# A change to a kernel

A Trainium2 kernel in Tile. Each change is traced through the code before it is run; then its result is given, and at the end why.

## The inputs

From the reference program:

~~~python
D_MODEL = 1024
BATCH = 1
SEQ = 1024
DEPTH = 2
ATTN_HEADS = 8
ATTN_KV_HEADS = 2
ATTN_HEAD_DIM = D_MODEL // ATTN_HEADS
ATTN_WIDTH = ATTN_HEADS * ATTN_HEAD_DIM
ATTN_KV_WIDTH = ATTN_KV_HEADS * ATTN_HEAD_DIM
ATTN_ROT_DIM = ATTN_HEAD_DIM // 4
IDX_HEADS = 8
IDX_DIM = 64
IDX_ROT_DIM = IDX_DIM // 4
INDEX_TOPK = 256
Q_BLOCK = 128
ROPE_THETA = 500000.0
GDN_HEADS = 8
GDN_DK = 128
GDN_DV = 128
GDN_QK_WIDTH = GDN_HEADS * GDN_DK
GDN_WIDTH = GDN_HEADS * GDN_DV
GDN_QKV_WIDTH = 2 * GDN_QK_WIDTH + GDN_WIDTH
CONV_K = 4
CHUNK = 64
N_BRANCH = 2
NORM_EPS = 1e-6
IN_SPLITS = [
    ATTN_WIDTH,
    ATTN_KV_WIDTH,
    ATTN_KV_WIDTH,
    ATTN_WIDTH,
    IDX_HEADS * IDX_DIM,
    IDX_DIM,
    IDX_HEADS,
    GDN_QKV_WIDTH,
    GDN_WIDTH,
    GDN_HEADS,
    GDN_HEADS,
    N_BRANCH * D_MODEL,
]
IN_COLS = sum(IN_SPLITS)
IN_SPLIT_IDX = [sum(IN_SPLITS[:i + 1]) for i in range(len(IN_SPLITS) - 1)]
kernel_name = "hybrid_dsa_gated_deltanet_parallel"
def setup_inputs(seed: int = 0) -> dict:
    key = jax.random.key(seed)
    ks = jax.random.split(key, 12)
    x = jax.random.normal(ks[0], (BATCH, SEQ, D_MODEL), jnp.float32)
    positions = jnp.broadcast_to(jnp.arange(SEQ, dtype=jnp.int32), (BATCH, SEQ))
    norm_gain = 1.0 + 0.02 * jax.random.normal(ks[1], (DEPTH, D_MODEL), jnp.float32)
    w_in = jax.random.normal(ks[2], (DEPTH, D_MODEL, IN_COLS), jnp.float32) * D_MODEL ** -0.5
    conv_w = jax.random.normal(ks[3], (DEPTH, CONV_K, GDN_QKV_WIDTH), jnp.float32) * CONV_K ** -0.5
    a_log = jnp.log(jax.random.uniform(ks[4], (DEPTH, GDN_HEADS), jnp.float32, 1.0, 16.0))
    dt = jnp.exp(jax.random.uniform(ks[5], (DEPTH, GDN_HEADS), jnp.float32,
                                    math.log(1e-3), math.log(1e-1)))
    dt_bias = dt + jnp.log(-jnp.expm1(-dt))
    gdn_norm_gain = 1.0 + 0.02 * jax.random.normal(ks[6], (DEPTH, GDN_DV), jnp.float32)
    idx_k_gain = 1.0 + 0.02 * jax.random.normal(ks[7], (DEPTH, IDX_DIM), jnp.float32)
    w_out = jax.random.normal(ks[8], (DEPTH, D_MODEL, D_MODEL), jnp.float32) * D_MODEL ** -0.5
    final_gain = 1.0 + 0.02 * jax.random.normal(ks[9], (D_MODEL,), jnp.float32)
    return {"x": x, "positions": positions, "norm_gain": norm_gain, "w_in": w_in,
            "conv_w": conv_w, "a_log": a_log, "dt_bias": dt_bias,
            "gdn_norm_gain": gdn_norm_gain, "idx_k_gain": idx_k_gain,
            "w_out": w_out, "final_gain": final_gain}
def setup_inputs(seed=0):
    import zlib
    import numpy as np
    out = dict(_drawn_inputs(seed))
    spreads = {}
    factors = {'norm_gain': 3.334, 'gdn_norm_gain': 6.059, 'idx_k_gain': 8.0, 'final_gain': 2.848}
    for name, (base, spread) in spreads.items():
        noise = np.random.default_rng([zlib.crc32(name.encode()), seed]).standard_normal(out[name].shape)
        drawn = base * np.exp(spread * noise) if base else spread * noise
        out[name] = __import__('jax').numpy.asarray(drawn.astype(out[name].dtype))
    for name, factor in factors.items():
        out[name] = (out[name] * factor).astype(out[name].dtype)
    return out
~~~

## The kernel

This version passes the check below. Parts that the changes do not touch are left out, as marked.

~~~python
import itertools
import math
from contextlib import ExitStack, contextmanager
import numpy as np
import concourse.bass as bass
import concourse.tile as tile
from concourse import mybir
from concourse._compat import with_exitstack
import concourse._compat as _compat
def _warn_once_fixed(msg, *args, **kwargs):
    kwargs.pop("level", None)
_compat.warn_once_per_call_stack = _warn_once_fixed
# ... lines 13 to 27 left out
P = 128
S = 1024
D = 1024
T = S // P
KT = D // P
HEADS = 8
KVH = 2
GROUP = HEADS // KVH
IDXH = 8
IDXD = 64
ROT = 16
TOPK = 256
EPS = 1e-6
THETA = 500000.0
C_Q, C_K, C_V, C_ZA, C_IDX, C_QKVB, C_ZB, C_BETA, C_GA, C_GB = (
    0, 1024, 1280, 1536, 2560, 3144, 6216, 7240, 7256, 8280)
IDXW = 600
BIG = 3.0e38
MASKED = -1.0e30
SEL = list(range(TOPK // P, T))
SEL_STAGES = [([5], [4, 3, 2]), ([7], [6])]
# ... lines 49 to 56 stand in the diff
AHEAD, PLANNED, BEHIND = 1000, 2000, -10
AT_DECAYS, AT_EXP, AT_KEYS, AT_QUERIES, AT_PRODUCTS, AT_ROW, AT_DECAYED, AT_VALUES = (
    76, (126, 130, 134, 138), (100, 106), (142, 147), (151, 155, 159, 163), 152, 184, (204, 210))
AT_SECOND, AT_PAIRS, AT_CHUNKS, AT_NORMS, AT_OUTPUTS = 38, 342, 374, 537, (546, 552)
AT_SQUARES, AT_SUMS, AT_ROOTS, AT_GAINS, AT_SCALED = 187, (458, 537), 550, (541, 545), (610, 616)
STEP_PAIRS, STEP_CHUNKS = 6, 7
LATE_KEYS, LATE_ROW = 32, 8
def instead(stack, then):
    stack.close()
    then()
    yield 0.0
def ap(t, offset, dims):
    return bass.AP(tensor=t.tensor, offset=t.offset + offset, ap=dims)
def interleave(gens):
    gens = list(gens)
    while gens:
        for g in list(gens):
            try:
                yield next(g)
            except StopIteration:
                gens.remove(g)
class Trunk:
    def __init__(self, ctx, tc, args):
# ... lines 80 to 83 left out
        self.const = ctx.enter_context(tc.tile_pool(name="const", bufs=1))
        self.dram = ctx.enter_context(tc.tile_pool(name="scratch", bufs=1, space=DRAM))
# ... lines 86 to 94 left out
        self.plan, self.count, self.act_last = [], 0, None
        ctx.enter_context(self.banks(acc=(1, 2), tr=(1, 2)))
    @contextmanager
    def banks(self, **tags):
        with self.tc.tile_pool(name="psum", bufs=1, space=PSUM) as pool:
# ... lines 100 to 103 left out
    def bank(self, tag):
        if tag == "acc" and "more" in self.tags:
            self.turn = (self.turn + 1) % 3
            tag = "more" if self.turn == 0 else tag
        pool, n, bufs = self.tags[tag]
        return pool.tile([P, 512 * n], F32, name=tag, bufs=bufs)
    def tr(self):
        return self.bank("tr")
    def rsqrt(self, v, n, y=None, rows=P):
        nc = self.nc
        if y is None:
            y = self.small.tile([P, n], F32, name="rs_y")[:rows]
        t = self.small.tile([P, n], F32, name="rs_t")[:rows]
# ... lines 117 to 134 left out
    def split(self, hi, lo, src, eng=None):
        self.split_hi = self.nc.scalar.copy(hi, src).ins
        self.split_lo = (eng or self.nc.vector).tensor_sub(lo, src, hi.bitcast(F32)).ins
    def identity(self):
        nc = self.nc
        self.ident = self.const.tile([P, P], F32, name="ident")
        nc.gpsimd.memset(self.ident, 0.0)
        nc.gpsimd.affine_select(self.ident, self.ident, pattern=[[-1, P]], compare_op=OP.not_equal, fill=1.0,
                                base=0, channel_multiplier=1)
    def warm_up(self):
        pt = self.tr()
        for _ in range(WARM):
            self.nc.tensor.matmul(pt, self.ident, self.ident[:, None, :].to_broadcast([P, 4, P]), start=True, stop=True)
    def constants(self, first):
# ... lines 149 to 174 left out
        nc.vector.tensor_add(self.quads, self.ident[:, 0:32], self.ident[:, 32:64])
        for q in (2, 3):
            nc.vector.tensor_add(self.quads, self.quads, self.ident[:, 32 * q:32 * q + 32])
        nc.vector.tensor_scalar(self.quads, self.quads, 1.0 / P, None, op0=OP.mult)
        self.feat, self.ig, self.nexpa, self.dtb = [], [], [], []
        for l in range(self.depth):
            rows = first.tile([P, P], F32, name="rows", bufs=2)
            nc.sync.dma_start(out=rows[0:96], in_=self.conv_w[l].rearrange("j (t c) -> (j t) c", c=P))
            nc.sync.dma_start(out=rows[96:97], in_=self.gdn_gain[l][None, :])
            pt = self.tr()
            nc.tensor.transpose(pt[:, :97], rows[:97], self.ident[:97, :97])
# ... lines 186 to 200 left out
    def rope_tables(self):
# ... lines 202 to 209 left out
        with self.tc.tile_pool(name="rope", bufs=1) as w:
# ... lines 211 to 215 left out
            for i, f in enumerate(freqs):
# ... lines 217 to 235 left out
            self.turned_tables = self.dram.tile([2, P, S], F32, name="turned")
            for i, a in enumerate((self.cos, self.sin)):
                rep = w.tile([P, T, 8, 16], F32, name="rep", bufs=2)
                nc.gpsimd.tensor_copy(rep, a[:, :, None, 0:16].to_broadcast([P, T, 8, 16]))
                tab = w.tile([P, S], F32, name="tab", bufs=2)
                for half in range(2):
                    pt = self.tr()
                    for t in range(4):
                        nc.tensor.transpose(pt[:, t * P:(t + 1) * P],
                                            rep[:, 4 * half + t].rearrange("p h f -> p (h f)"), self.ident)
# ... lines 246 to 249 left out
    def rope(self, pool, v, tok, which, heads, eng=None):
        eng = eng or self.nc.vector
        sl, half = which
        nt = tok.stop - tok.start
        shape = [P, nt, heads, half]
# ... lines 255 to 265 left out
    def squared(self, pool, xs, ts):
        ssq = self.small.tile([P, len(ts)], F32, name="n_ssq", bufs=4)
        for i, t in enumerate(ts):
# ... lines 269 to 279 left out
    def placed(self, hn, ht, t, half):
        pt = self.tr()
        for k in range(4):
            kk = 4 * half + k
            self.nc.tensor.transpose(pt[:, k * P:(k + 1) * P], hn[:, kk * P:(kk + 1) * P], self.ident)
        ks = slice(4 * half, 4 * half + 4)
        cs = slice(t * P, (t + 1) * P)
        self.split(ht[0][:, ks, cs], ht[1][:, ks, cs], pt.rearrange("p (k t) -> p k t", k=4))
    def make_h(self, pool, xs, gain, ht, ts, behind=None):
        with self.tc.issue_after(behind) if behind else ExitStack():
            ssq = self.squared(pool, xs, ts)
        rstd = self.inverse_root(ssq, len(ts))
        for i, t in enumerate(ts):
# ... lines 293 to 295 left out
    def in_order(self, steps):
        last, bb = {}, self.nc.cur_bb.bb
        for step in steps:
            n = len(bb.instructions)
            with ExitStack() as ctx:
                for i in last.values():
                    ctx.enter_context(self.tc.issue_after(i))
# ... lines 303 to 306 left out
    def first_tokens(self, p, ip, src, gain, ht, first):
        nc, w, ws = self.nc, self.w_in[0], first[0]
        xs = [p.tile([P, D], F32, name="x", bufs=T) for _ in range(T)]
        raw = ip.tile([P, T, IDXW], F32, name="idx_raw")
        def load(t):
            nc.sync.dma_start(out=xs[t], in_=src[t * P:(t + 1) * P])
        load(0)
        self.row(gain, self.norm_gain[0])
        load(1)
        for g in range(2):
            ks, rows = slice(4 * g, 4 * g + 4), w[4 * g * P:4 * (g + 1) * P]
            for o, c0, n in ((0, C_IDX + 300, 284), (284, C_BETA, 16)):
                nc.sync.dma_start(out=raw[:, ks, o:o + n], in_=rows[:, c0:c0 + n].rearrange("(k p) c -> p k c", p=P))
        for t in range(2, T):
            load(t)
# ... lines 322 to 332 left out
        def weight(k):
            hi, lo = (self.wp.tile([P, 512], F32R, name=n, bufs=KT) for n in ("w_hi", "w_lo"))
            self.split(hi[:, :300], lo[:, :300], raw[:, k, :300], nc.gpsimd if k % 2 else None)
            ws.append((hi, lo))
        order = [(square, 0), (root, 0), (norm, 0), (square, 1), (root, 1), (turn, 0, 0), (weight, 0), (turn, 0, 1),
                 *[(weight, k) for k in range(1, KT)], (norm, 1), (square, 2), (root, 2), (turn, 1, 0), (turn, 1, 1),
                 (norm, 2), (square, 3), (root, 3), (turn, 2, 0), (turn, 2, 1), (norm, 3)]
        self.in_order([lambda f=f: f[0](*f[1:]) for f in order])
        cast, self.settled = self.split_hi, self.split_lo
        for half in range(2):
            turn(3, half)
        for ts in ([4, 5], [6, 7]):
            self.make_h(p, xs, gain, ht, ts, cast)
    def tick(self, mm):
# ... lines 347 to 349 left out
        with self.tc.issue_after(mm.ins):
# ... lines 351 to 358 left out
    def planned(self, mm=None):
        while True:
            due = [x for x in self.plan if mm is None or x[0] <= self.count]
            if not due:
                return
            first = min(due, key=lambda x: x[:2])
            self.plan.remove(first)
            with ExitStack() as ctx:
                if mm is not None:
                    ctx.enter_context(self.tc.issue_after(mm))
                    ctx.enter_context(self.tc.issue_after(self.act_last))
                ctx.enter_context(self.tc.high_priority(offset=PLANNED))
                first[2]()
    def w_tiles(self, srcs, n):
        nc, pool = self.nc, self.wp
        raw = pool.tile([P, 512], F32, name="w_raw", bufs=3)
        for o, w, a in srcs:
            if isinstance(o, tuple):
                dst = raw.rearrange("p (k c) -> p k c", k=4)[:, o[0], o[1]:o[1] + w]
                if len(a.shape) == 3 and not isinstance(o[0], slice):
                    dst = dst.rearrange("p (h f) -> p h f", h=a.shape[1])
                nc.sync.dma_start(out=dst, in_=a)
                continue
            dst = raw[:, o:o + w]
            if len(a.shape) == 3:
                dst = dst.rearrange("p (k c) -> p k c", k=a.shape[1])
            nc.sync.dma_start(out=dst, in_=a)
        hi = pool.tile([P, 512], F32R, name="w_hi", bufs=KT)
        lo = pool.tile([P, 512], F32R, name="w_lo", bufs=KT)
        self.split(hi[:, :n], lo[:, :n], raw[:, :n])
        return hi, lo
    def token_weights(self, w, pieces, now=True):
        def tiles():
            for k in range(KT):
                srcs, o = [], 0
                for c0, width in pieces:
                    srcs.append((o, width, w[k * P:(k + 1) * P, c0:c0 + width]))
                    o += width
                yield self.w_tiles(srcs, o)
        ws, gen = [], tiles()
# ... lines 399 to 405 stand in the diff
        if then:
            order.sort(key=lambda x: (x[0], x[1]) if x[0] < T - 2 else (T - 2, x[1] + LAG * (x[0] == T - 1)))
# ... lines 408 to 421 stand in the diff
            if k % 4 == 3:
                self.tick(mm)
    def feat_weights(self, w, c0):
        return list(self.feat_tiles(w, c0))
    def feat_tiles(self, w, c0):
        for g in range(2):
            src = w[4 * g * P:4 * (g + 1) * P, c0:c0 + P].rearrange("(k p) c -> p k c", p=P)
            yield self.w_tiles([(0, 512, src)], 512)
    def query_tiles(self, w, j):
        half = ROT
        for g in range(2):
            rows = w[4 * g * P:4 * (g + 1) * P]
            srcs = []
            if j < 6:
                o = 0
                while o < P:
                    h, d = divmod(j * P + o, P - 2 * half)
                    n = min(P - o, P - 2 * half - d)
                    c0 = C_Q + h * P + 2 * half + d
                    srcs.append(((slice(0, 4), o), n, rows[:, c0:c0 + n].rearrange("(k p) c -> p k c", p=P)))
                    o += n
            else:
                c0 = half * (j - 6)
                for k in range(4):
                    src = rows[k * P:(k + 1) * P, C_Q:C_Q + D].rearrange("p (h d) -> p h d", d=P)
                    srcs.append(((k, 0), P, src[:, :, c0:c0 + half]))
            yield self.w_tiles(srcs, 512)
    def proj_feat(self, ws, half, act, evac, tag="acc"):
        hs = slice(half * 512, half * 512 + 512)
        acc = self.bank(tag if isinstance(tag, str) else next(tag))[:, :512]
        for k in range(KT):
            cs = slice((k % 4) * P, (k % 4 + 1) * P)
            for i, (a, b) in enumerate(((0, 0), (0, 1), (1, 0))):
                mm = self.nc.tensor.matmul(acc, ws[k // 4][a][:, cs], act[b][:, k, hs], start=k == 0 and i == 0,
                                           stop=k == KT - 1 and i == 2)
                self.count += 1
                if not (k == KT - 1 and i == 2):
                    self.planned(mm.ins)
            if k == KT // 2 - 1:
                self.tick(mm)
        evac(hs, acc)
        self.planned(mm.ins)
        self.tick(mm)
    def token_phase(self, l, ip, ht, first):
# ... lines 466 to 468 left out
        self.ya = dr.tile([HEADS, P, S], F32, name="ya_gate")
        self.q1, self.q2 = (dr.tile([P, S], F32, name=n) for n in ("q_first", "q_second"))
        self.q3 = dr.tile([6 * P, S], F32, name="q_rest")
        self.ks = dr.tile([S, 256], F32, name="ks")
        self.vs = dr.tile([S, 256], F32, name="vs")
        self.masks = {t: dr.tile([P, (t + 1) * P], BF16, name=f"mask{t}") for t in SEL}
        raw = ip.tile([P, T, IDXW], F32, name="idx_raw")
        copy = lambda t, a, o: nc.scalar.copy(raw[:, t, o:o + 300], a)
        def evac(t, a):
            st = ip.tile([P, 512], F32, name="stage", bufs=3)
            nc.scalar.copy(st, a)
            rows = slice(t * P, (t + 1) * P)
            v = st[:, :KVH * P].rearrange("p (o h d) -> p o h d", o=1, d=P)
            self.rope(ip, v, slice(t, t + 1), self.rope_a, KVH, nc.gpsimd)
            nc.gpsimd.dma_start(out=self.ks[rows], in_=st[:, :256])
            nc.gpsimd.dma_start(out=self.vs[rows], in_=st[:, 256:])
        kv = self.token_weights(w, [(C_K, 512)], False)
        second = self.token_weights(w, [(C_IDX, 300)], False)
        self.proj_tokens(first, ht, lambda t, a: copy(t, a, 300), then=second)
        if l == 0:
            with tc.tile_pool(name="rows", bufs=1) as p, tc.issue_after(self.settled):
                self.constants(p)
        self.proj_tokens(second, ht, lambda t, a: copy(t, a, 0), SEL[0], then=kv, lead=True)
        with tc.tile_pool(name="decay", bufs=1) as p:
            self.decays(l, p, raw)
        with tc.tile_pool(name="sel", bufs=1) as p, self.banks(wide=(2, 2)), ExitStack() as scoring:
            ps = scoring.enter_context(tc.tile_pool(name="tok", bufs=1))
            scores = {t: p.tile([P, (t + 1) * P], F32, name=f"scores{t}") for t in SEL}
            select = interleave([self.select(p, i, scores, *st) for i, st in enumerate(SEL_STAGES)])
# ... lines 498 to 500 left out
            self.beside = itertools.chain(self.index_scores(l, ps, raw, scores), instead(scoring, signs), select)
            turns = itertools.cycle(("acc", "wide"))
            def tags():
                while True:
                    yield next(turns) if self.scored else "acc"
# ... lines 506 to 509 left out
            self.proj_tokens(kv, ht, evac, tag=lambda t: next(tag), then=ahead)
            ahead = ahead[0]
            pair = lambda: ahead.extend([next(tiles), next(tiles)])
            def plain(j):
                def evac(hs, acc):
                    st = ip.tile([P, 512], F32, name="stage", bufs=3)
                    nc.scalar.copy(st, acc)
                    nc.gpsimd.dma_start(out=self.q3[j * P:(j + 1) * P, hs], in_=st)
                return evac
            def query(j, evac):
                for half in range(2):
                    self.proj_feat(ahead[2 * j:2 * j + 2], half, ht, evac, tag)
                    if half == 0 and j:
                        pair()
# ... lines 524 to 526 left out
            with tc.tile_pool(name="turn", bufs=1) as tp:
                tables = [tp.tile([P, S], F32, name=n) for n in ("cos_t", "sin_t")]
                for i in range(2):
                    nc.gpsimd.dma_start(out=tables[i], in_=self.turned_tables[i])
                xs = [tp.tile([P, S], F32, name=n) for n in ("x1", "x2")]
                for i in range(2):
                    query(6 + i, lambda hs, acc, i=i: nc.scalar.copy(xs[i][:, hs], acc))
                for half in range(2):
                    hs = slice(512 * half, 512 * half + 512)
                    (x1, x2), (co, si) = ([a[:, hs] for a in b] for b in (xs, tables))
# ... lines 537 to 544 left out
                    g.dma_start(out=self.q1[:, hs], in_=x1)
                    g.dma_start(out=self.q2[:, hs], in_=x2)
            pair()
# ... lines 548 to 550 left out
            for f in range(GATES[0]):
                self.gate_a(l, ht, f, turns, f + 1 if 1 <= f < GATES[0] - 1 else None)
# ... lines 553 to 556 left out
    def decays(self, l, p, raw):
# ... lines 558 to 562 left out
        nc.scalar.activation(self.beta, raw[:, :, 584:592], AF.Exp, scale=-1.0)
# ... lines 564 to 566 left out
        nc.vector.tensor_add(z, raw[:, :, 592:600], self.dtb[l][:, None, :].to_broadcast(shape))
# ... lines 568 to 584 left out
        pt = self.tr()
        for i, m in enumerate((self.tri_in, self.tri_out, self.tri_mid, self.ones)):
# ... lines 587 to 593 left out
        pr = self.tr()
        gh = by_head.rearrange("p h t -> p (h t)")
        nc.tensor.matmul(pr[:64, :P], gh, self.tri_mid, start=True, stop=True)
        nc.tensor.matmul(pr[:64, P:2 * P], gh, self.tri_in, start=True, stop=True)
        row = p.tile([64, 2, P], F32, name="row")
        nc.vector.tensor_copy(row[:, 0], pr[:64, :P])
        nc.scalar.activation(row[:, 1], pr[:64, P:2 * P], AF.Exp)
        self.rows = self.dram.tile([2, 8, S], F32, name="rows")
        nc.sync.dma_start(out=self.rows.rearrange("a h (t c) -> (h t) a c", c=P), in_=row)
    def index_scores(self, l, p, raw, scores):
# ... lines 604 to 606 left out
        nc.vector.tensor_scalar(wi, raw[:, :, 576:584], IDXH ** -0.5 * IDXD ** -0.5, None, op0=OP.mult)
# ... lines 608 to 610 left out
        kr = raw[:, :, 512:576]
# ... lines 612 to 621 left out
        kh = p.tile([P, S], F32R, name="k_hi")
        kl = p.tile([P, S], F32R, name="k_lo")
        for half in range(2):
            pt = self.tr()
            for i in range(4):
                nc.tensor.transpose(pt[:, i * P:(i + 1) * P], kn2[:, 4 * half + i].rearrange("p a d -> p (a d)"),
                                    self.ident)
            hs = slice(512 * half, 512 * half + 512)
            self.split(kh[:, hs], kl[:, hs], pt)
        t0 = SEL[0]
        def rotated(ts):
            q4 = raw[:, ts, 0:512].rearrange("p t (h d) -> p t h d", d=IDXD)
            self.rope(p, q4, ts, self.rope_i, IDXH)
        rotated(slice(t0, t0 + 1))
        def queries(t):
            qh, ql = (p.tile([P, IDXH // 2, P], F32R, name=nm, bufs=2) for nm in ("qi_hi", "qi_lo"))
            pt = self.tr()
            for i in range(IDXH // 2):
                nc.tensor.transpose(pt[:, i * P:(i + 1) * P], raw[:, t, i * P:(i + 1) * P], self.ident)
            self.split(*(a.rearrange("p h t -> p (h t)") for a in (qh, ql)), pt)
            return qh, ql
        later = queries(t0)
        yield SCORE_COST
        rotated(slice(t0 + 1, T))
        for t in SEL:
# ... lines 647 to 651 left out
            for i in range(0, IDXH // 2, some):
                rel = [p.tile([P, some, n], F32, name="relu", bufs=3) for _ in range(2)]
                ps = [self.bank("wide") for _ in range(2)]
                for u in range(some):
                    for cols in parts:
                        o = slice(512 * u + cols.start, 512 * u + cols.stop)
                        for j, (a, b) in enumerate(((qh, kh), (qh, kl), (ql, kh))):
                            for half in range(2):
                                rows = slice(IDXD * half, IDXD * half + IDXD)
                                nc.tensor.matmul(ps[half][:, o], a[rows, i + u], b[rows, cols], start=j == 0,
                                                 stop=j == 2)
                for half in range(2):
                    if some == 2:
                        nc.scalar.activation(rel[half], ps[half].rearrange("p (u c) -> p u c", u=2)[:, :, :n], AF.Relu)
                    else:
                        nc.scalar.activation(rel[half][:, 0], ps[half][:, :n], AF.Relu)
# ... lines 668 to 676 left out
                if i + some == 2 and t + 1 < T:
                    later = queries(t + 1)
                yield SCORE_COST * 2 * n * some / S
            nc.vector.tensor_tensor(sc[:, n - P:n], sc[:, n - P:n], self.causal_sel, op=OP.min)
    def select(self, p, which, scores, on_dve, on_act):
# ... lines 682 to 689 left out
        def count(i, thr, op):
            junk = p.tile([P, S + 32], F16, name="t_junk", bufs=1)
# ... lines 692 to 702 left out
        for b in range(30, -1, -1):
            for i in range(n_dve, nb):
                n = sc[i].shape[1]
                junk = self.sp.tile([P, S], F16, name="t_sign", bufs=6)
# ... lines 707 to 742 left out
        def signs(i):
            sg[i] = self.sp.tile([P, S], F16, name="t_sign", bufs=6)[:, :sc[i].shape[1]]
            nc.scalar.activation(sg[i], sc[i], AF.Sign, bias=f(bits, i), scale=-1.0, accum_out=cnt[:, i:i + 1])
        signs(0)
        for i, t in enumerate(blocks):
# ... lines 748 to 750 left out
            eq = p.tile([P, S], F16, name="t_eq", bufs=1)[:, :n]
            run = p.tile([P, S + 32], F16, name="t_junk", bufs=1)[:, :n]
# ... lines 753 to 761 left out
            nc.gpsimd.dma_start(out=self.masks[t], in_=msk)
            yield SEL_COST
    def gated(self, l, ht, cz, cg, tag="acc", dst=None):
        nc = self.nc
        w, p = self.w_in[l], self.wp
        ws = self.ahead.pop(cz, None) or [self.feat_weights(w, c) for c in (cz, cg)]
        for half in range(2):
            b = p.tile([P, 512], F32, name="gate", bufs=2) if dst is None else dst[:, 512 * half:512 * half + 512]
            for i in range(2):
                def evac(hs, acc):
# ... lines 772 to 781 left out
    def gate_steps(self, l, ht, f, tag, then=None, dst=None):
        for half, b in enumerate(self.gated(l, ht, C_ZA + f * P, C_GA + f * P, tag, dst)):
# ... lines 784 to 787 left out
    def feature_phase(self, l, ht):
        nc, tc = self.nc, self.tc
        self.yb = self.dram.tile([HEADS, P, S], F32, name="yb")
        self.turn, self.gate_last = 0, self.act_last
        with tc.tile_pool(name="early", bufs=1) as pe, tc.tile_pool(name="decays", bufs=1) as pd, \
                tc.tile_pool(name="late", bufs=1) as pl, tc.tile_pool(name="keys", bufs=1) as pk, \
                tc.tile_pool(name="feat", bufs=1) as p, self.banks(ch=(1, 2), oc=(1, 1), more=(1, 1)):
# ... lines 795 to 801 left out
            for h in range(HEADS + 1):
# ... lines 803 to 808 left out
                if h in GATED:
                    i = 1 + GATED.index(h)
                    for f in range(sum(GATES[:i]), sum(GATES[:i + 1])):
                        dst = None if h < HEADS else p.tile([P, S], F32, name="kf", bufs=3)
                        if h == 0:
                            self.ahead[C_ZA + f * P] = ws = []
                            for c, last in ((C_ZA, self.gate_last), (C_GA, self.keys_last)):
                                with tc.issue_after(last):
                                    ws.append(self.feat_weights(self.w_in[l], c + f * P))
# ... lines 818 to 821 left out
    def plan_head(self, p, hd, XF):
        nc = self.nc
        at = lambda pos, *steps, gap=0: [self.at(hd["at"] + pos + i * gap, f) for i, f in enumerate(steps)]
        at(AT_SECOND if hd["h"] == 1 else AT_DECAYS, lambda: self.decays_load(p, hd))
        for i, pos in enumerate(AT_EXP):
            at(pos, lambda i=i: self.decays_exp(hd, 2 * i))
        for half in range(2):
# ... lines 829 to 832 left out
        for i, pos in enumerate(AT_PRODUCTS):
# ... lines 834 to 847 left out
    def zeros(self, a):
        with self.tc.issue_after(self.behind):
            self.nc.vector.memset(a, 0.0)
    def decays_load(self, p, hd):
        nc, h = self.nc, hd["h"]
        E = hd["H"] = self.pd.tile([P, T, P], F32, name="H", bufs=2)
        with self.tc.issue_after((self.stored, self.taken, self.back)[min(h, 2)]):
            nc.sync.dma_start(out=E.rearrange("p t c -> p (t c)"), in_=ap(self.rows, h * S, [[0, P], [1, S]]))
        masked = nc.gpsimd.affine_select(E, E, pattern=[[0, T], [1, P]], compare_op=OP.is_ge, fill=MASKED, base=0,
                                         channel_multiplier=-1)
        qe = hd["qe"] = self.pe.tile([P, S], F32, name="qe", bufs=1)
        queue, prior = (nc.sync, self.back) if h == 1 else (nc.gpsimd, masked.ins)
        with self.tc.issue_after(prior):
            queue.dma_start(out=qe, in_=ap(self.rows, (HEADS + h) * S, [[0, P], [1, S]]))
# ... lines 862 to 864 left out
    def conv(self, l, p, ht, hd, name, base, bufs):
        nc = self.nc
        feat = self.feat[l]
        dst = hd[name] = p.tile([P, S], F32, name=name, bufs=bufs)
        col = base + hd["h"] * P
        cw = lambda j: feat[:, 24 * j + col // P:24 * j + col // P + 1]
        self.xps.append(self.xps.pop(0))
        xp = self.xps[0]
        def evac(hs, acc):
            o = hs.start
            nc.scalar.copy(xp[:, 4 + o:516 + o], acc)
            self.act_last = nc.scalar.activation(dst[:, hs], acc, AF.Copy, scale=cw(3)).ins
        ws = self.feat_weights(self.w_in[l], C_QKVB + col)
        for half in range(2):
            self.proj_feat(ws, half, ht, evac)
        last = self.act_last
        for j in range(3):
            nc.vector.scalar_tensor_tensor(dst, xp[:, 1 + j:1 + j + S], cw(j), dst, op0=OP.mult, op1=OP.add)
        th = xp[:, 4:4 + S]
# ... lines 884 to 889 left out
    def turned(self, src, half):
        pt = self.tr()
        for i in range(4):
            c = 4 * half + i
            self.nc.tensor.transpose(pt[:, i * P:(i + 1) * P], src[:, c * P:(c + 1) * P], self.ident)
# ... lines 895 to 899 left out
    def gdn_keys(self, p, hd, half):
# ... lines 901 to 905 left out
        cs = slice(4 * half, 4 * half + 4)
        pt = self.turned(hd["kf"], half)
        self.squares(pt, hd["ssq"][:, cs])
        nc.vector.tensor_mul(hd["kdec"][:, cs], pt.rearrange("p (c d) -> p c d", c=4),
                             self.egs[:, cs, h, None].to_broadcast([P, 4, P]))
# ... lines 911 to 920 left out
    def gdn_row(self, p, hd):
        nc, sm = self.nc, self.small
        ptc = self.tr()
        nc.tensor.transpose(ptc[:T, :P], hd["nc"], self.ident)
# ... lines 925 to 953 left out
    def gdn_roots(self, hd):
        nc = self.nc
        pt = self.tr()[:32, :32]
# ... lines 957 to 959 left out
        rs = self.rsqrt(ms, 32, rows=32)
        row = self.dram.tile([32, 32], F32, name="roots", bufs=2)
        nc.gpsimd.dma_start(out=row, in_=rs)
        nc.gpsimd.dma_start(out=hd["vb"].rearrange("p c i -> p (c i)"), in_=ap(row, 0, [[0, P], [1, S]]))
# ... lines 964 to 966 left out
    def gdn_products(self, p, hd, c):
# ... lines 968 to 972 left out
        for i in range(2):
            cs = slice((c + i) * P, (c + i + 1) * P)
            for j, a in enumerate((kf, hd["qf"])):
                o0 = 256 * i + P * j
                nc.tensor.matmul(pg[:, o0:o0 + P], kf[:, cs], a[:, cs], start=True, stop=True)
# ... lines 978 to 980 left out
    def gdn_inverse(self, p, hd):
        with self.tc.high_priority(offset=AHEAD - PLANNED):
# ... lines 983 to 987 left out
        pt = self.turned(hd["vv"], half)
# ... lines 989 to 991 left out
    def gdn_chunks(self, p, hd):
# ... lines 993 to 999 left out
        for c in range(T):
            cs = slice(c * P, (c + 1) * P)
            if st is None:
                r = vb[:, c]
            else:
                pk = self.bank("ch")[:, :P]
                nc.tensor.matmul(pk, kf[:, cs], st, start=True, stop=True)
# ... lines 1007 to 1009 left out
            pu = self.bank("ch")[:, :P]
# ... lines 1011 to 1014 left out
            if c < T - 1:
                pn = self.bank("ch")[:, :P]
# ... lines 1017 to 1022 left out
            po = self.bank("oc")[:, :P]
            turn = (lambda a, b: (b, a)) if flat else (lambda a, b: (a, b))
            if st is not None:
                nc.tensor.matmul(po, *turn(qf[:, cs], st), start=True, stop=False)
            nc.tensor.matmul(po, *turn(A[:, c], u), start=st is None, stop=True)
            nc.scalar.copy(vb[:, c], po)
            if flat:
                nc.scalar.activation(A[:, c], po, AF.Square)
            else:
                junk = self.pl.tile([P, P], F32, name="o_junk", bufs=1)
                nc.scalar.activation(junk, po, AF.Square, accum_out=osq[:, c:c + 1])
            st = new
            yield
    def gdn_finish(self, l, p, ht, hd):
# ... lines 1037 to 1045 left out
        def outputs(half):
            h, b = hd["h"], gates[half]
            pt = self.tr()
            for i in range(4):
                nc.tensor.transpose(pt[:, i * P:(i + 1) * P], hd["vb"][:, 4 * half + i], self.ident)
            self.behind = nc.vector.scalar_tensor_tensor(b, pt, feat[:, 96:97], b, op0=OP.mult, op1=OP.mult).ins
            nc.sync.dma_start(out=self.yb[h, :, 512 * half:512 * half + 512], in_=b)
# ... lines 1053 to 1058 left out
        def scaled(half):
            y = flat("vb", half)
            nc.gpsimd.tensor_mul(y, y, gates[half])
            nc.gpsimd.dma_start(out=self.yb[hd["h"], :, 512 * half:512 * half + 512], in_=y)
# ... lines 1063 to 1069 left out
        for half in range(2):
            self.at(max(hd["at"] + AT_OUTPUTS[half], self.count + 2), lambda half=half: outputs(half))
    def inverse_blocks(self, p, H, ccomp):
        nc = self.nc
        hs = self.dram.tile([T, 4, 32, 32], F32, name="hscr", bufs=2)
        for b in range(4):
            bs = slice(32 * b, 32 * b + 32)
            nc.sync.dma_start(out=hs[:, b].rearrange("c j i -> j c i"), in_=H[bs, :, bs])
        ln = self.pl.tile([P, 32, 32], F32, name="wide", bufs=1)
        for q in range(4):
            self.taken = nc.sync.dma_start(out=ln[32 * q:32 * q + 32], in_=hs.rearrange("c b j i -> (c b) j i")).ins
        scaled = nc.vector.tensor_mul(ln, ln, ccomp[:, None, :].to_broadcast([P, 32, 32]))
        X = self.pl.tile([P, 8, 32], F32, name="xc", bufs=1)
        with self.tc.issue_after(scaled.ins):
# ... lines 1084 to 1097 left out
    def inverse_pairs(self, p, hd, XF):
        nc, nc_ = self.nc, hd["nc"]
        XT = H = hd["H"]
        with self.tc.issue_after(self.behind):
# ... lines 1102 to 1109 left out
        py = self.bank("ch")
# ... lines 1111 to 1116 left out
        pw, pz = self.bank("ch"), self.bank("ch")
# ... lines 1118 to 1129 left out
        py, pz = self.bank("ch"), self.bank("ch")
# ... lines 1131 to 1135 left out
        def scaled(cs):
            cs, n = slice(cs.start, cs.stop), len(cs)
            nc.vector.tensor_mul(y3[m, cs], py[m, 64 * cs.start:64 * cs.stop].rearrange("p (c i) -> p c i", c=n),
                                 nc_[m, cs, None].to_broadcast([64, n, 64]))
        def written(cs):
            cs, n = slice(cs.start, cs.stop), len(cs)
            nc.scalar.copy(XT[k, cs, m], pz[k, 64 * cs.start:64 * cs.stop].rearrange("p (c i) -> p c i", c=n))
# ... lines 1143 to 1147 left out
            across(a)
            back(b)
        scaled(second)
        written(first)
        yield
        for c in second:
            back(c)
        written(second)
    def attention(self, l, ht, src, dst):
        with self.banks(wide=(1, 3), out=(1, 1)):
            with self.tc.tile_pool(name="rowp", bufs=1) as self.rp, self.tc.tile_pool(name="att", bufs=1) as p:
                mx = self.mixture(l, p, ht)
            return mx, self.out_half(l, mx, src, dst)
    def out_half(self, l, mx, src, dst):
        nc = self.nc
        def evac(t, a):
            rows = slice(t * P, (t + 1) * P)
            x = self.wp.tile([P, 512], F32, name="th", bufs=2)
            nc.gpsimd.dma_start(out=x, in_=src[rows, :512])
            self.halved = nc.vector.tensor_add(x, x, a).ins
# ... lines 1168 to 1185 stand in the diff
                    nc.tensor.transpose(pt[:, i * P:(i + 1) * P], raw[:, 4 * half + i], self.ident)
                hs = slice(512 * half, 512 * half + 512)
# ... lines 1188 to 1223 stand in the diff
        n = (t + 1) * P
# ... lines 1225 to 1235 stand in the diff
        nc.sync.dma_start(out=raw[2 * half:], in_=self.q3.rearrange("(h d) s -> d h s", d=P - 2 * half)[:, heads, ts])
        ga, yb = (p.tile([P, GROUP, P], F32, name=nm, bufs=2) for nm in ("ga", "yb_t"))
        nc.sync.dma_start(out=ga, in_=self.ya[heads, :, ts].rearrange("h p t -> p h t"))
# ... lines 1239 to 1253 stand in the diff
                ps = self.bank("wide")
                for j, (a, b) in enumerate(((0, 0), (0, 1), (1, 0))):
                    nc.tensor.matmul(ps[:, :w], qt[a][:, i], kt[b][:, g, o:o + w], start=j == 0, stop=j == 2)
                least, nmax = nmax, self.small.tile([P, 1], F32, name="a_nmax", bufs=8)
                nc.vector.tensor_tensor_reduce(row[:, o:o + e], ps[:, :e], mask[:, o:o + e], -scale, least, OP.add,
                                               OP.min, nmax)
            den = self.small.tile([P, 1], F32, name="a_den", bufs=4)
            nc.scalar.activation(row, row, AF.Exp, bias=nmax, scale=-1.0, accum_out=den)
            nc.vector.reciprocal(den, den)
# ... lines 1263 to 1296 stand in the diff
        rest = None
        for l in range(self.depth):
            new = self.dram.tile([S, D], F32, name=f"x{l}")
            with tc.tile_pool(name="idx", bufs=1) as ip:
                with tc.tile_pool(name="io", bufs=1) as p:
                    gain = p.tile([P, D], F32, name="gain")
                    if l:
                        self.row(gain, self.norm_gain[l])
                    first = self.token_weights(self.w_in[l], [(C_IDX + 300, 284), (C_BETA, 16)], False)
                    if l:
                        ht = rest[0]
                        def each(t, xs):
                            nc.gpsimd.dma_start(out=src[t * P:(t + 1) * P, 512:], in_=xs[t][:, 512:])
                            self.make_h(p, xs, gain, ht, [t])
                        self.residual(l, p, src, rest, first, each)
                    else:
                        ht = [self.act.tile([P, KT, S], F32R, name=n) for n in ("hi_t", "lo_t")]
                        self.first_tokens(p, ip, src, gain, ht, first)
                self.token_phase(l, ip, ht, first)
            self.feature_phase(l, ht)
            rest = self.attention(l, ht, src, new)
            self.before, src = src, new
        with tc.tile_pool(name="io", bufs=1) as p:
            gain = p.tile([P, D], F32, name="gain")
            self.row(gain, self.final_gain)
            xs = self.residual(self.depth, p, src, rest)
            with tc.issue_after(self.halved):
                self.finish(p, xs, gain)
    def row(self, a, v):
        self.nc.sync.dma_start(out=a, in_=ap(v, 0, [[0, P], [1, D]]))
    def residual(self, l, p, src, rest, then=None, each=None):
        nc = self.nc
        xs = []
        for t in range(T):
            a = p.tile([P, D], F32, name="x", bufs=T)
            rows = slice(t * P, (t + 1) * P)
            nc.gpsimd.dma_start(out=a[:, 512:], in_=self.before[rows, 512:])
            nc.gpsimd.dma_start(out=a[:, :512], in_=src[rows, :512])
            xs.append(a)
        def evac(t, a):
# ... lines 1337 to 1340 left out
        self.proj_tokens(rest[1], rest[0], evac, then=then, lead=True)
        return xs
    def finish(self, p, xs, gain):
# ... lines 1344 to 1348 left out
        for t in range(T):
            ssq = [self.small.tile([P, 1], F32, name=f"f_ssq{i}", bufs=4) for i in range(2)]
            for a, hs in zip(ssq, halves):
                junk = p.tile([P, 512], F32, name="sq_junk", bufs=2)
                nc.scalar.activation(junk, xs[t][:, hs], AF.Square, accum_out=a)
# ... lines 1354 to 1357 left out
            rows = slice(t * P, (t + 1) * P)
            if t == T - 1:
                hs = halves[0]
                nc.scalar.activation(y[:, hs], ahead, AF.Copy, scale=rstd)
                nc.scalar.dma_start(out=out[rows, hs], in_=y[:, hs])
            for hs in halves[t == T - 1:]:
                nc.vector.scalar_tensor_tensor(y[:, hs], xs[t][:, hs], rstd, gain[:, hs], op0=OP.mult, op1=OP.mult)
                nc.sync.dma_start(out=out[rows, hs], in_=y[:, hs])
# ... lines 1366 to 1370 left out
_OUTS = [((1, S, D), "float32")]
def kernel(**inputs):
# ... lines 1373 to 1380 left out
    for i, (shape, dtype) in enumerate(_OUTS):
# ... lines 1382 to 1387 left out
~~~

## The check

Each version is built for the chip and then run in the instruction-level simulator with its race detector on. The run must end, and the outputs must be finite and agree with the reference within bounds. A version can fail by a data race, a semaphore race, a deadlock, NaN or inf, wrong values, a read of memory that it has not written, or a refusal by the build. The simulator fills memory that was never written with NaN and refuses most reads of bytes that still belong to an earlier tile. Tile gives a tile its slot at its first write; tiles of one tag take their slots in the order in which the code first writes them, while other ready work may be reordered; a deadlock over slots is found when the kernel is built.

## Change 1, to the kernel above

~~~diff
--- before.py
+++ after.py
@@ -49,8 +49,8 @@
 SHARE, SCORE_COST, SEL_COST = 2.0, 1.5, 1.5
 GATES = (4, 1, 1, 1, 1)
 GATED = (0, HEADS - 1, HEADS)
-FIRST = 2
-LATER = 1
+TURNS = (7, 0, 6, 1, 5, 2, 4, 3)
+WIDE = 4
 BETWEEN = 4
 WARM = 6
 LAG = 2
@@ -399,7 +399,7 @@
         if now:
             ws.extend(gen)
         return ws, sum(x[1] for x in pieces), gen
-    def proj_tokens(self, weights, act, evac, t0=0, tag=lambda t: "acc", then=None, lead=False):
+    def proj_tokens(self, weights, act, evac, t0=0, tag=lambda t: "acc", then=None, lead=False, turns=range(T)):
         nc = self.nc
         ws, n, _ = weights
         order = [(t, k) for t in range(t0, T) for k in range(KT)]
@@ -408,14 +408,15 @@
         if lead:
             order.sort(key=lambda x: (t0, x[1] + LAG * (x[0] > t0)) if x[0] < t0 + 2 else (t0 + 2, 0))
         acc = {}
-        for t, k in order:
+        for i, k in order:
+            t = turns[i]
             if t not in acc:
-                acc[t] = self.bank(tag(t))
+                acc[t] = self.bank(tag(i))
             ts = slice(t * P, (t + 1) * P)
-            for i, (a, b) in enumerate(((act[0], 0), (act[0], 1), (act[1], 0))):
-                mm = nc.tensor.matmul(acc[t][:, :n], a[:, k, ts], ws[k][b][:, :n], start=k == 0 and i == 0,
-                                      stop=k == KT - 1 and i == 2)
-            if then and t == T - 1:
+            for j, (a, b) in enumerate(((act[0], 0), (act[0], 1), (act[1], 0))):
+                mm = nc.tensor.matmul(acc[t][:, :n], a[:, k, ts], ws[k][b][:, :n], start=k == 0 and j == 0,
+                                      stop=k == KT - 1 and j == 2)
+            if then and i == T - 1:
                 then[0].append(next(then[2]))
             if k == KT - 1:
                 evac(t, acc.pop(t)[:, :n])
@@ -1168,18 +1169,15 @@
             nc.gpsimd.dma_start(out=dst[rows, :512], in_=x)
         rest = self.token_weights(self.w_out[l], [(512, 512)], False)
         self.proj_tokens(self.token_weights(self.w_out[l], [(0, 512)]), mx, evac,
-                         tag=lambda t: "out" if t < BETWEEN or t % 3 == 1 else "acc", then=rest)
+                         tag=lambda i: "out" if i < BETWEEN or i % 3 == 1 else "acc", then=rest, turns=TURNS)
         return rest
     def mixture(self, l, p, ht):
         nc = self.nc
         kt = [p.tile([P, KVH, S], F32R, name=n) for n in ("kt_hi", "kt_lo")]
         vt = [p.tile([P, T, 256], F32R, name=n) for n in ("vt_hi", "vt_lo")]
-        def load(a, g):
-            r = self.rp.tile([P, T, P], F32, name="pr", bufs=3)
-            nc.sync.dma_start(out=r, in_=a[:, g * P:(g + 1) * P].rearrange("(t p) c -> p t c", p=P))
-            return r
         def keys(g):
-            raw = load(self.ks, g)
+            raw = self.rp.tile([P, T, P], F32, name="pr", bufs=GROUP)
+            nc.sync.dma_start(out=raw, in_=self.ks[:, g * P:(g + 1) * P].rearrange("(t p) c -> p t c", p=P))
             for half in range(2):
                 pt = self.tr()
                 for i in range(4):
@@ -1188,36 +1186,37 @@
                 self.split(kt[0][:, g, hs], kt[1][:, g, hs], pt)
         def vals(g):
             gs = slice(g * P, g * P + P)
-            self.split(vt[0][:, :, gs], vt[1][:, :, gs], load(self.vs, g))
-        order = [(t, g) for t in range(FIRST) for g in range(KVH)]
-        order = sorted(order, key=lambda a: a[1]) + [(t, g) for t in range(FIRST, T) for g in range(KVH)]
-        units = [(t, g, pair) for t, g in order for pair in range(0, GROUP, 2)]
+            for half in range(2):
+                hs = slice(4 * half, 4 * half + 4)
+                raw = p.tile([P, 4, P], F32, name="ps", bufs=GROUP)
+                nc.sync.dma_start(out=raw, in_=self.vs[512 * half:512 * half + 512, gs].rearrange(
+                    "(t p) c -> p t c", p=P))
+                self.split(vt[0][:, hs, gs], vt[1][:, hs, gs], raw)
+        units = [(t, g) for i in range(0, T, 2) for g in range(KVH) for t in TURNS[i:i + 2]]
         self.mask = {}
         qs, rows, mx = {}, {}, None
         keys(0)
-        for k in range(-3, len(units)):
-            if k + 3 < len(units):
-                t, g, pair = units[k + 3]
-                if pair == 0:
-                    qs[t, g] = self.queries(p, t, g)
-            if -2 <= k < 0:
-                with self.tc.issue_after(self.act_last):
-                    vals(k + 2)
-            if k == -3:
-                keys(1)
+        for k in range(-2, len(units)):
+            if k + 2 < len(units):
+                qs[k + 2] = self.queries(p, *units[k + 2])
+            if k == -2:
                 turns = itertools.cycle(("acc", "out"))
                 gates = itertools.chain(*[self.gate_steps(l, ht, f, turns) for f in range(sum(GATES[:4]), HEADS)])
                 next(gates)
-            if 0 <= k + 1 < len(units):
-                t, g, pair = units[k + 1]
-                rows[k + 1] = self.probabilities(p, qs[t, g], kt, g, pair)
-            if k == LATER:
+                keys(1)
+            if k == -1:
+                with self.tc.issue_after(self.act_last):
+                    vals(0)
+            if k + 1 in qs:
+                rows[k + 1] = self.probabilities(p, qs[k + 1], kt)
+            if k == 0:
                 for _ in gates:
                     pass
                 mx = [self.act.tile([P, KT, S], F32R, name=n) for n in ("hi_t", "lo_t")]
+            if k == 1:
+                vals(1)
             if k >= 0:
-                t, g, pair = units[k]
-                self.values(p, qs[t, g], rows.pop(k), vt, g, pair, mx)
+                self.values(p, qs.pop(k), rows.pop(k), vt, mx)
         return mx
     def queries(self, p, t, g):
         nc = self.nc
@@ -1225,11 +1224,11 @@
         ts = slice(t * P, (t + 1) * P)
         heads = slice(GROUP * g, GROUP * g + GROUP)
         if g == 0 and t in SEL:
-            self.mask[t] = p.tile([P, S], BF16, name="mask", bufs=2)
-            nc.sync.dma_start(out=self.mask[t][:, :n], in_=self.masks[t])
+            m = self.mask[t] = p.tile([P, S if t >= WIDE else 512], BF16, name="mask" if t >= WIDE else "mask_s")
+            nc.sync.dma_start(out=m[:, :n], in_=self.masks[t])
         elif g == 0:
             self.mask[t] = self.causal01[:, (1 - t) * P:]
-        raw = self.rp.tile([P, GROUP, P], F32, name="qraw", bufs=2)
+        raw = self.rp.tile([P, GROUP, P], F32, name="qraw", bufs=1)
         half = ROT
         nc.sync.dma_start(out=raw[0:half], in_=self.q1.rearrange("(h f) s -> f h s", f=half)[:, heads, ts])
         nc.sync.dma_start(out=raw[half:2 * half], in_=self.q2.rearrange("(h f) s -> f h s", f=half)[:, heads, ts])
@@ -1239,15 +1238,17 @@
         nc.sync.dma_start(out=yb, in_=self.yb[heads, :, ts].rearrange("h p t -> p h t"))
         qt = [p.tile([P, GROUP, P], F32R, name=nm, bufs=2) for nm in ("qt_hi", "qt_lo")]
         self.split(*qt, raw)
-        return dict(t=t, qt=qt, ga=ga, yb=yb, mask=self.mask[t])
-    def probabilities(self, p, q, kt, g, pair):
+        return dict(t=t, g=g, qt=qt, ga=ga, yb=yb, mask=self.mask[t])
+    def probabilities(self, p, q, kt):
         nc = self.nc
         scale = P ** -0.5
-        qt, mask, n = q["qt"], q["mask"], (q["t"] + 1) * P
+        t, g, qt, mask = (q[k] for k in ("t", "g", "qt", "mask"))
+        n = (t + 1) * P
         rows = []
-        for i in range(pair, pair + 2):
+        for i in range(GROUP):
             nmax = BIG
-            row = (p if i > pair else self.rp).tile([P, S], F32, name="ps" if i > pair else "pr", bufs=2 if i > pair else 3)[:, :n]
+            row = (self.rp.tile([P, S], F32, name="pr", bufs=GROUP) if t >= WIDE else
+                   p.tile([P, 512], F32, name="ps", bufs=GROUP))[:, :n]
             e = n if n <= 512 else n // 2
             w = max(e, 256)
             for o in range(0, n, e):
@@ -1263,34 +1264,26 @@
             nc.scalar.activation(row, row, AF.Copy, scale=den)
             rows.append(row)
         return rows
-    def values(self, p, q, rows, vt, g, pair, mx):
-        nc = self.nc
-        t, ga = q["t"], q["ga"]
-        po = self.bank("acc")[:, :2 * P]
-        for j0 in range(0, t + 1, 2):
-            js = range(j0, min(j0 + 2, t + 1))
-            m = 2 * P * len(js)
+    def values(self, p, q, rows, vt, mx):
+        nc = self.nc
+        t, g, ga = q["t"], q["g"], q["ga"]
+        po = self.bank("acc")
+        for j in range(t + 1):
             pt = self.tr()
-            for j in js:
-                for i in range(2):
-                    o = 2 * P * (j - j0) + P * i
-                    nc.tensor.transpose(pt[:, o:o + P], rows[i][:, j * P:(j + 1) * P], self.ident)
+            for i in range(GROUP):
+                nc.tensor.transpose(pt[:, i * P:(i + 1) * P], rows[i][:, j * P:(j + 1) * P], self.ident)
             pth = p.tile([P, 512], F32R, name="pt_hi", bufs=2)
             ptl = p.tile([P, 512], F32R, name="pt_lo", bufs=2)
-            self.split(pth[:, :m], ptl[:, :m], pt[:, :m])
-            for j in js:
-                vh, vl = (a[:, j, g * P:(g + 1) * P] for a in vt)
-                cs = slice(2 * P * (j - j0), 2 * P * (j - j0 + 1))
-                for i, (a, b) in enumerate(((vh, pth), (vl, pth), (vh, ptl))):
-                    with self.tc.high_priority(offset=BEHIND):
-                        nc.tensor.matmul(po, a, b[:, cs], start=j == 0 and i == 0, stop=j == t and i == 2)
-        ps = slice(pair, pair + 2)
-        nc.vector.scalar_tensor_tensor(ga[:, ps], po.rearrange("p (h t) -> p h t", h=2), 0.25, ga[:, ps],
+            self.split(pth, ptl, pt)
+            vh, vl = (a[:, j, g * P:(g + 1) * P] for a in vt)
+            for i, (a, b) in enumerate(((vh, pth), (vl, pth), (vh, ptl))):
+                with self.tc.high_priority(offset=BEHIND):
+                    nc.tensor.matmul(po, a, b, start=j == 0 and i == 0, stop=j == t and i == 2)
+        nc.vector.scalar_tensor_tensor(ga, po.rearrange("p (h t) -> p h t", h=GROUP), 0.25, ga,
                                        op0=OP.mult, op1=OP.mult)
-        if pair + 2 == GROUP:
-            heads, ts = slice(GROUP * g, GROUP * g + GROUP), slice(t * P, (t + 1) * P)
-            nc.vector.tensor_add(ga, ga, q["yb"])
-            self.split(mx[0][:, heads, ts], mx[1][:, heads, ts], ga)
+        nc.vector.tensor_add(ga, ga, q["yb"])
+        heads, ts = slice(GROUP * g, GROUP * g + GROUP), slice(t * P, (t + 1) * P)
+        self.split(mx[0][:, heads, ts], mx[1][:, heads, ts], ga)
     def run(self):
         nc, tc = self.nc, self.tc
         src = self.x.rearrange("b s d -> (b s) d")
~~~

### Trace

1. The diff, in order.
   - Constants: `FIRST`, `LATER` give way to `TURNS = (7, 0, 6, 1, 5, 2, 4, 3)` and `WIDE = 4`.
   - `proj_tokens`: the loop index `i` becomes a position and `t = turns[i]` the token block. `tag` and `then` go by position.
   - `out_half`: passes `turns=TURNS`.
   - `mixture`: new `keys` tile (tag "pr", 4 slots), `vals` in two halves (tag "ps", 4 slots of 2 KiB), units of (t, g) in a new order, queries two units ahead, gates drained at `k == 0`.
   - `queries`: tags "mask" and "mask_s", "qraw" down to one slot.
   - `probabilities`: four rows per unit, in "pr" or "ps".
   - `values`: a whole "acc" bank for four heads, one j per transpose bank.

2. `proj_tokens`. With default `turns=range(T)`, t equals i and nothing changes. In `out_half` the order is sorted for positions 6 and 7, lagged by 2. Position 6 takes "acc" (6 % 3 = 0) and position 7 takes "out" (7 % 3 = 1), so the two open groups have different banks. `then[0].append(next(then[2]))` fires for i = 7, k = 0..7: eight weight tiles, `KT` of them. `acc` is keyed by t and popped by t. `evac(t, ...)` writes the rows of the real t, each once. The renaming to `j` keeps `start` and `stop` on the right matmuls. This hunk closes.

3. The units. `range(0, T, 2)` with `TURNS[i:i+2]` gives 0:(7,0), 1:(0,0), 2:(7,1), 3:(0,1), 4:(6,0), 5:(1,0), and at the end 12:(4,0), 13:(3,0), 14:(4,1), 15:(3,1). Sixteen units, every (t, g) once. Even units are wide (t ≥ 4), odd ones small, so "pr" and "ps" alternate.

4. Tag "pr", 4 slots. keys(0) and keys(1) take the first two, unit 0 at k = -1 the next four, so its third row waits for the transposes of keys(0), which stand earlier. Unit 2 takes four at k = 1, after `values` of unit 0 at k = 0. Unit 14 at k = 13 follows values(12). No wait looks forward here.

5. Tag "ps", 4 slots. vals(0) at k = -1 takes two, unit 1 at k = 0 takes four, the third and fourth waiting for the splits of vals(0). vals(1) at k = 1 takes two more, and these wait for rows 0 and 1 of unit 1. Their last readers are transposes in values(1), written after vals(1). Does that close a cycle? Those transposes need only rows(1), the identity and a "tr" bank. values(1) has g = 0 and j = 0, so it reads `vt[..., 0, 0:128]`, from vals(0). Nothing there needs vals(1), and other ready work may go ahead of the waiting DMA. Unit 3 takes four at k = 2, after both. No cycle.

6. Queries' tags. "qt_*" has 2 slots: that of unit k+2 waits for probabilities(k), which stood at iteration k-1. "ga" and "yb_t" have 2 slots: unit k+2 waits for values(k), later in the same iteration, but values(k) needs nothing from queries(k+2). "qraw" has one slot, freed by the split in the same call.

7. mask(7) is last read by probabilities of unit 2 at k = 1, and mask(6) is first written by queries(4) at k = 2. mask_s for t = 2 belongs to units 9 and 11, for t = 3 to units 13 and 15, the first of them queried at k = 11 after probabilities(11) at k = 10. Widths 384 and 512 fit in 512. For t = 0 and 1 the causal slices are unchanged. The masks close.

8. Space per partition: "pr" +4 KiB, "ps" unchanged (2 × 4 against 4 × 2), "qraw" -2, masks 2 + 1 against 4, so about +1 KiB. The growth is small and the total cannot be formed.

9. PSUM in `values`. `po` is one 512-column "acc" bank, one accumulation group over j = 0..t with `start` at j = 0. By the Trainium skill's PSUM page one bank holds 512 fp32 and a second group's first_mm in the same bank and quadrant would clear the first's bits; only one group lives in this bank. Four transposes fill columns 0..511 of a "tr" bank, and all 512 are split. Banks: acc 2 + tr 2 + wide 3 + out 1 = 8.

10. `mx` at k = 0 uses the names "hi_t" and "lo_t", like `ht`. All uses of `ht` by the gates stand before its creation, so values(0) may wait for them without a cycle.

11. Who writes the bytes that `ga` reads? `ga` comes from `self.ya[heads, :, ts]`. The gate of f is in `ya[f]`: GATES = (4, 1, 1, 1, 1) puts f = 0..3 in the token phase, 4, 5, 6 in the feature phase, and `range(sum(GATES[:4]), HEADS)` = {7} in `mixture`. Head 7 belongs to g = 1. `next(gates)` at k = -2 takes the first step, and `for _ in gates: pass` takes the rest at k = 0. `gate_steps` loops `for half, b in enumerate(self.gated(...))`, so its steps go by half of the tokens; half 0 is tokens 0..511 and half 1 is 512..1023. The body's store and yield are left out, but the drain at k = 0, set before `mx` reuses the storage of `ht`, shows work remaining after the first step.

12. Which unit first needs half 1 of head 7? Unit 2 is (7, 1), tokens 896..1023. `qs[k + 2] = self.queries(p, *units[k + 2])` calls it at k = 0, at the top of the iteration. The drain `if k == 0: for _ in gates` stands below it. So the load of `ya[4:8, :, 896:1024]` is traced before the store of `ya[7, :, 512:1024]`. Tile takes its dependencies from trace order: the load does not wait for that store; the store waits for the load instead.

13. Against the version before: g = 1 was first queried at unit 4, (0, 1), at k = 1, also above the drain at `LATER` = 1. It read tokens 0..127, half 0, which `next(gates)` had covered. Blocks t ≥ 4 came much later. The old order was thus safe with half 0 alone, and the new order puts block 7 third. The suspicion does not close.

14. What the load returns. In layer 0 `ya` is a fresh scratch tile, and head 7's half 1 has no earlier writer. The simulator's fill there is NaN. If the load were let through, `scalar_tensor_tensor(ga, po, 0.25, ga, ...)` would multiply it, `tensor_add` keep it, the split put it into `mx` for head 7, block 7, and the output projection spread it over the rows of that block. In layer 1 the same order would recur.

15. Is there a deadlock from the reversed order? The store of half 1 waits for the load of ga(2), that waits for values(0), and values(0) waits for the projections reading `ht`, not for the store. No cycle, so the build is not stopped by it.

16. Weighing: slots, masks, banks and the turned projection close. The one fault is `ya[7]` half 1 read at k = 0 before its store, met on every schedule if the gate's first step covers only half 0. The forecast is NaN from unwritten scratch DRAM, with its report as a read of unwritten memory next. The reservation is the unseen yield in `gate_steps`.

Verdict before the run: it produces NaN or inf (chance of passing: 14 in 100).

### Result

The version produced NaN or inf.

~~~text
NonfiniteError: ya_gate_375 has 16384 nan elements, 25%
~~~

## Trying a fix

Step 12 found it: `queries` of unit 2, (7, 1), precedes the gate drain at `k == 0`. The load of `ya[4:8, :, 896:1024]` holds 65536 elements; the message's 16384, 25%, are one head of four, head 7. Draining first supplies its store before that load.

~~~diff
--- before.py
+++ after.py
@@ -1198,4 +1198,7 @@
         keys(0)
         for k in range(-2, len(units)):
+            if k == 0:
+                for _ in gates:
+                    pass
             if k + 2 < len(units):
                 qs[k + 2] = self.queries(p, *units[k + 2])
@@ -1211,6 +1214,4 @@
                 rows[k + 1] = self.probabilities(p, qs[k + 1], kt)
             if k == 0:
-                for _ in gates:
-                    pass
                 mx = [self.act.tile([P, KT, S], F32R, name=n) for n in ("hi_t", "lo_t")]
             if k == 1:
~~~

Every step of `gates` is now traced before the first load of `ya` for g = 1, so that load waits for the store of half 1 of head 7. `gates` exists from k = -2, and `mx` still follows the drain. No tile or bank is added; only queries(2) and probabilities(1) move behind the gate projections, which need neither. A race or wrong value hidden behind the NaN remains the main risk, and a small one. Chance of passing: 88 in 100.

The patched version passed the check.

The pass confirms that draining `gates` ahead of the first g = 1 load of `ya` removes the NaN, with no further fault in the check; it was not run on a chip. This cures the fault. It gives up the place of queries(2) and probabilities(1) ahead of the remaining gate projections. That the missing part was head 7's second half rests on the left-out `gate_steps`; the full drain covers either half. The hunks of the change were not tested singly.

## Why change 1 failed

The deciding rule is that Tile takes dependencies from the order of the code: a store written after a load is held behind that load, and the load never waits for it. The earlier version also queried g = 1 above its drain, but only for (0, 1), tokens 0..127, which the first gate step had likely stored. A chip would be harmed (not run): the load fetches whatever scratch DRAM held, and those bytes go into `mx`.

The trace in hindsight. The forecast was right. Step 12 decided it, placing the load of block 7 for g = 1 above the drain; step 14 followed it to the NaN fill. Recounted: the earlier order reached (0, 1) at unit 4, queried at k = 1 with `LATER` 1; the space change is +4 - 2 - 1 = +1 KiB; the banks sum to 8. Steps 11 to 13 rested on the left-out body of `gate_steps`, guessing that its first step stores only half 0. The share in the message fits that, and so does the pass of the patched version, though neither shows the body. The repeat in layer 1 that step 14 names was not seen in the failing run; the patched version passed with both layers.

To carry over. When a change reorders the units of a loop that also drains a generator of producers, list for each unit the slice of DRAM it loads and check that the producer's store of that slice is traced earlier, since a load traced first gets no wait on it.
